# Retention-to-mix hand-over: SBUF layout of the early-loaded constants, the epsilon columns, the mix buffers, and the final waits on state stores

A Trainium2 kernel in raw Bass, reviewed for correctness before it was run.

## The reference

~~~python
import math
import jax, jax.numpy as jnp
from jax import lax
import numpy as np
D_MODEL = 1024
BATCH = 1
SEQ = 1024
DEPTH = 2
DEC_BATCH = 8
DEC_SEQ = 8
PAST_LEN = 8192
PAGE_SIZE = 128
N_MIXERS = 2
N_RET_LAYERS = (DEPTH + 1) // 2
N_SSM_LAYERS = DEPTH // 2
RET_HEADS = 4
RET_DK = D_MODEL // RET_HEADS
RET_DV = 2 * RET_DK
RET_VW = RET_HEADS * RET_DV
RET_IN = 2 * RET_HEADS * RET_DK + 2 * RET_VW
SSM_DINNER = 2 * D_MODEL
SSM_HEADDIM = 64
SSM_HEADS = SSM_DINNER // SSM_HEADDIM
SSM_GROUPS = 8
SSM_DSTATE = 128
SSM_CONV = 4
SSM_CONVDIM = SSM_DINNER + 2 * SSM_GROUPS * SSM_DSTATE
SSM_IN = 2 * SSM_DINNER + 2 * SSM_GROUPS * SSM_DSTATE + SSM_HEADS
CHUNK = 128
ROPE_BASE = 10000.0
EPS = 1e-6
kernel_name = "retnet_mamba2_interleaved_decode_step"
def _rms(x, axis=-1):
    xf = x.astype(jnp.float32)
    return xf * lax.rsqrt(jnp.mean(xf * xf, axis=axis, keepdims=True) + EPS)
def rmsnorm(x, g):
    return (_rms(x) * g.astype(jnp.float32)).astype(x.dtype)
def rope(x, pos):
    half = x.shape[-1] // 2
    freqs = ROPE_BASE ** (-jnp.arange(half, dtype=jnp.float32) / half)
    ang = pos.astype(jnp.float32)[:, None] * freqs[None, :]
    cos = jnp.cos(ang)[None, :, None, :]
    sin = jnp.sin(ang)[None, :, None, :]
    xf = x.astype(jnp.float32)
    x1, x2 = xf[..., :half], xf[..., half:]
    return jnp.concatenate([x1 * cos - x2 * sin, x1 * sin + x2 * cos], axis=-1).astype(x.dtype)
def chunked_linear_recurrence(q, k, v, log_a, s0):
    b, L, h, dk = q.shape
    dv = v.shape[-1]
    c = CHUNK if L % CHUNK == 0 else L
    n = L // c
    def to_chunks(t):
        return jnp.moveaxis(t.astype(jnp.float32).reshape((b, n, c) + t.shape[2:]), 1, 0)
    qs, ks, vs, las = to_chunks(q), to_chunks(k), to_chunks(v), to_chunks(log_a)
    mask = jnp.tril(jnp.ones((c, c), dtype=bool))
    def step(s, inp):
        qc, kc, vc, lac = inp
        cum = jnp.cumsum(lac, axis=1)
        cum_t = jnp.moveaxis(cum, 1, 2)
        diff = cum_t[..., :, None] - cum_t[..., None, :]
        decay = jnp.exp(jnp.where(mask, diff, -jnp.inf))
        scores = jnp.einsum('bihd,bjhd->bhij', qc, kc) * decay
        intra = jnp.einsum('bhij,bjhe->bihe', scores, vc)
        cross = jnp.einsum('bihd,bhde->bihe', qc, s) * jnp.exp(cum)[..., None]
        tail = jnp.exp(cum[:, -1:, :] - cum)
        s_new = jnp.exp(cum[:, -1, :])[..., None, None] * s + jnp.einsum('bjhd,bjh,bjhe->bhde', kc, tail, vc)
        return s_new, intra + cross
    s_fin, out = lax.scan(step, s0.astype(jnp.float32), (qs, ks, vs, las))
    out = jnp.moveaxis(out, 0, 1).reshape(b, L, h, dv)
    return out.astype(v.dtype), s_fin.astype(s0.dtype)
def retention_layer(h, s0, pos, w_in, head_norm, w_out):
    b, L, _ = h.shape
    proj = h @ w_in
    qk = RET_HEADS * RET_DK
    q = proj[..., :qk].reshape(b, L, RET_HEADS, RET_DK)
    k = proj[..., qk:2 * qk].reshape(b, L, RET_HEADS, RET_DK)
    v = proj[..., 2 * qk:2 * qk + RET_VW].reshape(b, L, RET_HEADS, RET_DV)
    gate = proj[..., 2 * qk + RET_VW:]
    q = rope(q, pos)
    k = rope(k, pos) * (RET_DK ** -0.5)
    log_gamma = jnp.log(1.0 - 2.0 ** (-5.0 - jnp.arange(RET_HEADS, dtype=jnp.float32)))
    log_a = jnp.broadcast_to(log_gamma, (b, L, RET_HEADS))
    o, s_new = chunked_linear_recurrence(q, k, v, log_a, s0)
    o = (_rms(o).reshape(b, L, RET_VW) * head_norm.astype(jnp.float32)).astype(h.dtype)
    return (o * jax.nn.silu(gate)) @ w_out, s_new
def ssd_layer(h, s0, conv0, w_in, conv_w, conv_b, dt_bias, a_log, d_skip, gate_norm, w_out):
    b, L, _ = h.shape
    proj = h @ w_in
    z = proj[..., :SSM_DINNER]
    xbc = proj[..., SSM_DINNER:SSM_DINNER + SSM_CONVDIM]
    dt_raw = proj[..., SSM_DINNER + SSM_CONVDIM:]
    xpad = jnp.concatenate([conv0.astype(xbc.dtype), xbc], axis=1)
    conv = conv_b
    for w in range(SSM_CONV):
        conv = conv + xpad[:, w:w + L] * conv_w[w]
    xbc_c = jax.nn.silu(conv)
    new_conv = xpad[:, L:]
    gn = SSM_GROUPS * SSM_DSTATE
    xs = xbc_c[..., :SSM_DINNER].reshape(b, L, SSM_HEADS, SSM_HEADDIM)
    rep = SSM_HEADS // SSM_GROUPS
    bm = jnp.repeat(xbc_c[..., SSM_DINNER:SSM_DINNER + gn].reshape(b, L, SSM_GROUPS, SSM_DSTATE), rep, axis=2)
    cm = jnp.repeat(xbc_c[..., SSM_DINNER + gn:].reshape(b, L, SSM_GROUPS, SSM_DSTATE), rep, axis=2)
    dt = jax.nn.softplus(dt_raw.astype(jnp.float32) + dt_bias.astype(jnp.float32))
    a = -jnp.exp(a_log.astype(jnp.float32))
    log_a = dt * a
    v = xs * dt[..., None].astype(xs.dtype)
    y, s_new = chunked_linear_recurrence(cm, bm, v, log_a, s0)
    y = (y + xs * d_skip[:, None]).reshape(b, L, SSM_DINNER)
    g = y * jax.nn.silu(z)
    g = _rms(g.reshape(b, L, SSM_GROUPS, SSM_DINNER // SSM_GROUPS)).reshape(b, L, SSM_DINNER)
    g = (g * gate_norm.astype(jnp.float32)).astype(h.dtype)
    return g @ w_out, new_conv
def trunk(x, ret_states, ssm_states, conv_states, pos, ret_norm, ret_w_in, ret_head_norm, ret_w_out,
          ssm_norm, ssm_w_in, ssm_conv_w, ssm_conv_b, ssm_dt_bias, ssm_a_log, ssm_d, ssm_gate_norm,
          ssm_w_out, final_norm):
    h = x
    ret_new, ssm_new, conv_new = [], [], []
    for i in range(DEPTH):
        j = i // N_MIXERS
        if i % N_MIXERS == 0:
            out, s = retention_layer(rmsnorm(h, ret_norm[j]), ret_states[j], pos,
                                     ret_w_in[j], ret_head_norm[j], ret_w_out[j])
            ret_new.append(s)
        else:
            out, s, cv = ssd_layer_full(rmsnorm(h, ssm_norm[j]), ssm_states[j], conv_states[j],
                                        ssm_w_in[j], ssm_conv_w[j], ssm_conv_b[j], ssm_dt_bias[j],
                                        ssm_a_log[j], ssm_d[j], ssm_gate_norm[j], ssm_w_out[j])
            ssm_new.append(s)
            conv_new.append(cv)
        h = h + out
    return rmsnorm(h, final_norm), jnp.stack(ret_new), jnp.stack(ssm_new), jnp.stack(conv_new)
def ssd_layer_full(h, s0, conv0, w_in, conv_w, conv_b, dt_bias, a_log, d_skip, gate_norm, w_out):
    b, L, _ = h.shape
    proj = h @ w_in
    z = proj[..., :SSM_DINNER]
    xbc = proj[..., SSM_DINNER:SSM_DINNER + SSM_CONVDIM]
    dt_raw = proj[..., SSM_DINNER + SSM_CONVDIM:]
    xpad = jnp.concatenate([conv0.astype(xbc.dtype), xbc], axis=1)
    conv = conv_b
    for w in range(SSM_CONV):
        conv = conv + xpad[:, w:w + L] * conv_w[w]
    xbc_c = jax.nn.silu(conv)
    new_conv = xpad[:, L:]
    gn = SSM_GROUPS * SSM_DSTATE
    rep = SSM_HEADS // SSM_GROUPS
    xs = xbc_c[..., :SSM_DINNER].reshape(b, L, SSM_HEADS, SSM_HEADDIM)
    bm = jnp.repeat(xbc_c[..., SSM_DINNER:SSM_DINNER + gn].reshape(b, L, SSM_GROUPS, SSM_DSTATE), rep, axis=2)
    cm = jnp.repeat(xbc_c[..., SSM_DINNER + gn:].reshape(b, L, SSM_GROUPS, SSM_DSTATE), rep, axis=2)
    dt = jax.nn.softplus(dt_raw.astype(jnp.float32) + dt_bias.astype(jnp.float32))
    log_a = dt * (-jnp.exp(a_log.astype(jnp.float32)))
    v = xs * dt[..., None].astype(xs.dtype)
    y, s_new = chunked_linear_recurrence(cm, bm, v, log_a, s0)
    y = (y + xs * d_skip[:, None]).reshape(b, L, SSM_DINNER)
    g = y * jax.nn.silu(z)
    g = _rms(g.reshape(b, L, SSM_GROUPS, SSM_DINNER // SSM_GROUPS)).reshape(b, L, SSM_DINNER)
    g = (g * gate_norm.astype(jnp.float32)).astype(h.dtype)
    return g @ w_out, s_new, new_conv
def setup_inputs(seed: int = 0) -> dict:
    key = jax.random.key(seed)
    ks = jax.random.split(key, 24)
    nr, ns = N_RET_LAYERS, N_SSM_LAYERS
    f32 = jnp.float32
    dt0 = jnp.exp(jax.random.uniform(ks[17], (ns, SSM_HEADS), f32) * (math.log(0.1) - math.log(0.001)) + math.log(0.001))
    return {
        "x_prompt": jax.random.normal(ks[0], (BATCH, SEQ, D_MODEL), f32),
        "x_sample": jax.random.normal(ks[1], (DEC_BATCH, DEC_SEQ, D_MODEL), f32),
        "state_ret": 0.1 * jax.random.normal(ks[2], (nr, DEC_BATCH, RET_HEADS, RET_DK, RET_DV), f32),
        "state_ssm": 0.1 * jax.random.normal(ks[3], (ns, DEC_BATCH, SSM_HEADS, SSM_DSTATE, SSM_HEADDIM), f32),
        "state_conv": jax.random.normal(ks[4], (ns, DEC_BATCH, SSM_CONV - 1, SSM_CONVDIM), f32),
        "ret_norm": 1.0 + 0.02 * jax.random.normal(ks[5], (nr, D_MODEL), f32),
        "ret_w_in": jax.random.normal(ks[6], (nr, D_MODEL, RET_IN), f32) * D_MODEL ** -0.5,
        "ret_head_norm": 1.0 + 0.02 * jax.random.normal(ks[7], (nr, RET_VW), f32),
        "ret_w_out": jax.random.normal(ks[8], (nr, RET_VW, D_MODEL), f32) * RET_VW ** -0.5,
        "ssm_norm": 1.0 + 0.02 * jax.random.normal(ks[9], (ns, D_MODEL), f32),
        "ssm_w_in": jax.random.normal(ks[10], (ns, D_MODEL, SSM_IN), f32) * D_MODEL ** -0.5,
        "ssm_conv_w": jax.random.normal(ks[11], (ns, SSM_CONV, SSM_CONVDIM), f32) * SSM_CONV ** -0.5,
        "ssm_conv_b": 0.01 * jax.random.normal(ks[12], (ns, SSM_CONVDIM), f32),
        "ssm_dt_bias": dt0 + jnp.log(-jnp.expm1(-dt0)),
        "ssm_a_log": jnp.log(jax.random.uniform(ks[13], (ns, SSM_HEADS), f32, 1.0, 16.0)),
        "ssm_d": 1.0 + 0.02 * jax.random.normal(ks[14], (ns, SSM_HEADS), f32),
        "ssm_gate_norm": 1.0 + 0.02 * jax.random.normal(ks[15], (ns, SSM_DINNER), f32),
        "ssm_w_out": jax.random.normal(ks[16], (ns, SSM_DINNER, D_MODEL), f32) * SSM_DINNER ** -0.5,
        "final_norm": 1.0 + 0.02 * jax.random.normal(ks[18], (D_MODEL,), f32),
    }
def reference(x_prompt, x_sample, state_ret, state_ssm, state_conv, ret_norm, ret_w_in, ret_head_norm,
              ret_w_out, ssm_norm, ssm_w_in, ssm_conv_w, ssm_conv_b, ssm_dt_bias, ssm_a_log, ssm_d,
              ssm_gate_norm, ssm_w_out, final_norm):
    weights = (ret_norm, ret_w_in, ret_head_norm, ret_w_out, ssm_norm, ssm_w_in, ssm_conv_w, ssm_conv_b,
               ssm_dt_bias, ssm_a_log, ssm_d, ssm_gate_norm, ssm_w_out, final_norm)
    bp = x_prompt.shape[0]
    dt = x_prompt.dtype
    ret0 = jnp.zeros((N_RET_LAYERS, bp, RET_HEADS, RET_DK, RET_DV), dt)
    ssm0 = jnp.zeros((N_SSM_LAYERS, bp, SSM_HEADS, SSM_DSTATE, SSM_HEADDIM), dt)
    conv0 = jnp.zeros((N_SSM_LAYERS, bp, SSM_CONV - 1, SSM_CONVDIM), dt)
    pos_p = jnp.arange(x_prompt.shape[1], dtype=jnp.int32)
    pos_s = PAST_LEN + jnp.arange(x_sample.shape[1], dtype=jnp.int32)
    y_prompt, ret_p, ssm_p, conv_p = trunk(x_prompt, ret0, ssm0, conv0, pos_p, *weights)
    y_sample, ret_s, ssm_s, conv_s = trunk(x_sample, state_ret, state_ssm, state_conv, pos_s, *weights)
    return (y_prompt, y_sample, ret_p, ret_s, ssm_p, ssm_s, conv_p, conv_s)
_drawn_inputs = setup_inputs
def setup_inputs(seed=0):
    import zlib
    import numpy as np
    out = dict(_drawn_inputs(seed))
    spreads = {}
    factors = {'ret_head_norm': 3.385,
     'ssm_conv_b': 3.686,
     'ssm_d': 7.986,
     'ssm_gate_norm': 4.233,
     'final_norm': 2.895}
    for name, (base, spread) in spreads.items():
        noise = np.random.default_rng([zlib.crc32(name.encode()), seed]).standard_normal(out[name].shape)
        drawn = base * np.exp(spread * noise) if base else spread * noise
        out[name] = __import__('jax').numpy.asarray(drawn.astype(out[name].dtype))
    for name, factor in factors.items():
        out[name] = (out[name] * factor).astype(out[name].dtype)
    return out
~~~

## The kernel before

This version read memory that it had not written, or went out of bounds:

~~~text
RuntimeError: Attempt to read data for sbuf tensor r_ident (id: 7) accessed memory that's potentially conflicting with
  - r_pairs (line 2440, 
~~~

Parts that the change does not touch are left out, as marked.

~~~python
import numpy as np
import concourse.bass as bass
from concourse import mybir
from contextlib import ExitStack
F32 = mybir.dt.float32
F32R = mybir.dt.float32r
ALU = mybir.AluOpType
ACT = mybir.ActivationFunctionType
P = 128
D = 1024
SEQ = 1024
DB, DS = 8, 8
NS = DB * DS
T = SEQ + NS
KD = D // P
BLK = 4
TB = T // BLK
BANK = 512
NCH = SEQ // P
RH, RDK, RDV = 4, 256, 512
RIN = 2 * RH * RDK + 2 * RH * RDV
INNER = 2 * D
KI = INNER // P
SG, SHG, SDS, SHD = 8, 4, 128, 64
SHEADS = SG * SHG
CONVDIM = INNER + 2 * SG * SDS
SIN = 2 * INNER + 2 * SG * SDS + SHEADS
TAP = 4
PAST = 8192
EPS = 1e-6
CINW = TAP - 1 + SEQ + DB * (TAP - 1 + DS)
CTAIL = (1 + DB) * (TAP - 1)
CROWS = TAP + 1 + DB * (TAP - 1)
B = 8
def shape_constants():
    half = RDK // 2
    freqs = (10000.0 ** (-np.arange(half) / half)).astype(np.float32)
    pos = np.concatenate([np.arange(SEQ), PAST + np.tile(np.arange(DS), DB)]).astype(np.float32)
# ... lines 39 to 58 left out
    return {
# ... lines 60 to 66 left out
        "seqcol": (t[:, None] // DS == np.arange(DB)[None, :]).astype(f),
        "least": np.where(i[:, None] <= i[None, :], -far, far).astype(f),
        "least_s": np.where(same & (t[:, None] <= t[None, :]), -far, far).astype(f),
        "upto": (i[:, None] <= i[None, :]).astype(f),
# ... lines 71 to 78 left out
def phase_heads(nc, sb, ps, sem, A, qk_out, vg_out, first_loads):
    PAIRS, KH, HT = RIN // P // 2, KD // 2, T // 2
    HB = HT // 2
    TILES = [(h, P * j, min(P, HT - P * j)) for h in range(2) for j in range((HT + P - 1) // P)]
    NT, NH = len(TILES), len(TILES) // 2
    XB, TP = 3, 3
    ORDER = (0, 1, 2, 3, 4, 5, 6)
# ... lines 86 to 89 left out
    SPLIT = (B11, B21, B22, T3, T1, T2, T4)
    ADDED = {T1: 1, T3: 2, T2: 3, T4: 4}
    SLOT, SLOT_1 = (0, 1, 2, 3, 0, 1, 2), (0, 0, 2, 1, 2, 3, 1)
    kinds = ["copy"] * (INNER // P // 2) + ["rope"] * (RH * RDK // P) + ["gate"] * (INNER // P // 2)
    ROPE = kinds.index("rope")
    COLS = {"copy": 2 * RH * RDK // P, "rope": -2 * ROPE, "gate": 0}
    w_v = A["ret_w_in"][0, :, :].rearrange("(k p) n -> p k n", p=P)
    sample = A["x_sample"].rearrange("b s d -> (b s) d")
    with ExitStack() as ctx:
# ... lines 99 to 106 left out
        ident = sb(ctx, "x1ident", [P, P], F32)
        ms, eps = sb(ctx, "x1ms", [P, NT], F32), sb(ctx, "x1eps", [P, 1], F32)
        with ExitStack() as c:
            sb(c, "room_w1", [P, 4, KH, P], F32)
# ... lines 111 to 163 left out
        with nc.Block() as block:
# ... lines 165 to 328 left out
            def _(act):
# ... lines 330 to 343 left out
                def roots(t):
# ... lines 345 to 348 left out
                    act.wait_ge(squared, t + 1)
                    nc.scalar.activation(m, m, ACT.Ln, bias=eps[0:w, 0:1], scale=1.0 / D).then_inc(log, 1)
                    act.wait_ge(log, t + 1)
                    nc.scalar.activation(m, m, ACT.Exp, scale=-0.5).then_inc(root, 1)
# ... lines 353 to 369 left out
                def tanh(u, s, n, tile, half, there):
                    Q = 4 * u - 4 * kinds.index("gate") + n
# ... lines 372 to 435 left out
            def _(dve):
# ... lines 437 to 568 left out
                def pair(v, s, kind, prev, first, last):
# ... lines 570 to 598 left out
                    if kind == "gate":
                        gate(u, s, 2, 0, 1)
                nc.vector.memset(eps[:, :], EPS).then_inc(eps_in, 1)
                dma_wait(dve, gain_in, 1)
                for t in range(NT + 1):
# ... lines 604 to 629 left out
def phase_retention(nc, sb, ps, sem, A, O, qk_in, vg_in, g_dram, ss_dram, weights, spare, first_loads, next_tile, stale):
    NV = RDV // P
    NK = RDK // P
    STEPS = RH * NCH
    with ExitStack() as ctx:
        SL = first_loads.SL
# ... lines 636 to 642 left out
        S = sb(ctx, "r_S", [P, NK, RDV], F32)
# ... lines 644 to 667 left out
        chunk_in, early, consts = first_loads.chunk_in, first_loads.early, first_loads.consts
        state_in, state_out = ([sem(f"r_{n}{i}") for i in range(2)] for n in ("sin", "stored"))
        g_out, ss_out = ([sem(f"r_{n}{i}") for i in range(3)] for n in ("g_out", "ss_out"))
        (rows_out, zeroed, paired, samples_in, gates_in, S_out, k_t, v_t, sc_mm, k_ev, v_ev, sc_ev, q_dec, q_hi, q_own,
         y_mm, squared, sq_half, sq_sum, gated, ss_mm, ss_ev, st_mm, st_add, s_high, s_low, cr_mm, cr_ev, k_own, halves,
         sb_mm, sb_add) = (sem("r_" + n) for n in (
             "rows_out", "zeroed", "paired", "samples_in", "gates_in", "S_out", "k_t", "v_t", "sc_mm", "k_ev", "v_ev",
             "sc_ev", "q_dec", "q_hi", "q_own", "y_mm", "squared", "sq_half", "sq_sum", "gated", "ss_mm", "ss_ev", "st_mm",
             "st_add", "s_high", "s_low", "cr_mm", "cr_ev", "k_own", "halves", "sb_mm", "sb_add"))
        OWN = NS // DB
# ... lines 678 to 700 left out
        with nc.Block() as block:
            @block.sync
            def _(sp):
# ... lines 704 to 745 left out
                for x in stale:
                    sp.sem_clear(x)
                for t in range(STEPS):
                    h, c = divmod(t, NCH)
                    if t >= 2:
                        load_state(t)
                    if c == 1 and h:
                        store_sums(t - 1)
                        store_samples(h - 1)
                        load_gates(h)
                    if t + SL < STEPS:
                        load_chunk(t + SL)
                    if h == RH - 1:
                        if c == 0:
                            weights.load_gain(sp)
                        for k in range(2 * c, 2 * c + 2):
                            weights.load(sp, k)
                    store_gated(t)
                    if t == STEPS - 3:
                        n = (RH - 1) * (NCH // 2) + 1
                        dma_wait(sp, g_out[0], n)
                        dma_wait(sp, ss_out[0], n)
                        next_tile.load(sp)
                    if c == 1 and h:
                        store_sample_sums(h - 1)
                    elif t:
                        store_sums(t - 1)
                    if c == 2 and h + 1 < RH:
                        load_samples(h + 1)
                store_sums(STEPS - 1)
                store_samples(RH - 1)
                store_sample_sums(RH - 1)
                for i in range(3):
                    n = RH * (1 if i == 2 else NCH // 2)
                    next_tile.unfinished += [(g_out[i], n), (ss_out[i], n)]
                next_tile.unfinished += [(state_out[0], STEPS // 2), (state_out[1], STEPS // 2), (S_out, RH)]
            @block.tensor
            def _(pe):
                dma_wait(pe, early, 3)
                def turn(n, sums, kT_in, vT_in):
                    wait(pe, v_ev, n)
                    for k in range(NV):
                        last = nc.tensor.transpose(v_ps[:, k * P:(k + 1) * P], vT_in(k), ident[:, :])
                    last.then_inc(v_t, 1)
                    wait(pe, k_ev, n)
                    wait(pe, sc_ev, n)
                    wait(pe, ss_ev, sums)
                    for k in range(NK):
                        last = nc.tensor.transpose(k_ps[:, k * P:(k + 1) * P], kT_in(k), ident[:, :])
                    last.then_inc(k_t, 1)
                def turn_chunk(t, sums):
                    loaded(pe, t)
                    turn(chunk_turn(t), sums, lambda k: qk[:, t % SL, NK + k, :], lambda k: vg[:, t % SL, k, :])
                def turn_samples(h, sums):
                    dma_wait(pe, samples_in, 5 * (h + 1))
                    turn(samples_turn(h), sums, lambda k: kks[:, k, :, :].rearrange("p a t -> p (a t)"),
                         lambda k: vvs[:, k, :, :].rearrange("p a t -> p (a t)"))
                def scores(n, sums, qT_in, kT_in, r):
                    pe.wait_ge(k_ev, n + 1)
                    wait(pe, sc_ev, n)
                    wait(pe, ss_ev, sums)
                    for k in range(NK):
                        last = nc.tensor.matmul(sc_ps[0:r, 0:r], kT_in[:, k, :], qT_in[:, k, :],
                                                start=(k == 0), stop=(k == NK - 1))
                    last.then_inc(sc_mm, 1)
                def chunk_scores(t, sums):
                    scores(chunk_turn(t), sums, qk[:, t % SL, 0:NK, :], qk[:, t % SL, NK:2 * NK, :], P)
# ... lines 813 to 875 left out
                sums = 0
                for t in range(STEPS):
                    h, c = divmod(t, NCH)
                    following = t + 1 < STEPS
                    if c == 1 and h:
                        sample_rows(h - 1)
# ... lines 882 to 896 left out
                    if c == 0:
# ... lines 898 to 901 left out
                        scores(samples_turn(h), sums, qs, kks[:, :, 0, :], NS)
                sample(STEPS - 1)
                squares(chunk_y(STEPS - 1), P, 9 * RH, 9 * RH)
                sample_rows(RH - 1)
                squares(samples_y(RH - 1), NS, 9 * RH, 9 * RH)
            @block.scalar
            def _(act):
# ... lines 909 to 961 left out
                def store_sample(x):
                    act.wait_ge(sb_add, x + 1)
                    act.dma_start(head_rows(O["ret_sample"][:, x % NCH], x // NCH), s_out[:, x % 2, :, :]).then_inc(state_out[x % 2], 16)
                def store_state(h):
                    act.wait_ge(st_add, NCH * (h + 1))
                    act.dma_start(head_rows(O["ret_prompt"][:, 0], h), S[:, :, :]).then_inc(S_out, 16)
                nc.scalar.preload_act_table_set("natural_log_exp_and_others")
                prepare(0)
                dma_wait(act, consts, 3)
                act.wait_ge(zeroed, 2)
                for t in range(STEPS):
                    h, c = divmod(t, NCH)
                    following = t + 1 < STEPS
                    if c == 0 and h:
                        store_state(h - 1)
# ... lines 977 to 981 left out
                        prepare(t + 1)
                    if c == 1:
                        own(t - 1)
                    if t:
                        state_high(t - 1)
                    if c == 1 and h:
                        take_sample_sums(h - 1)
                    elif t:
                        take_sums(t - 1)
                    if t >= 2:
                        store_sample(t - 2)
                    square(chunk_y(t), P)
                    if c == 0:
                        if h:
                            take_cross(h - 1)
                            take_sums(t)
                        samples_by_tokens(h)
                        queries_high(h)
                    if 0 < c < NCH - 1 and h == RH - 1:
                        for k in range(2 * c - 2, 2 * c):
                            weights.high(act, k)
                store_state(RH - 1)
                own(STEPS - 1)
                state_high(STEPS - 1)
                store_sample(STEPS - 2)
                next_tile.roots(act)
                take_cross(RH - 1)
                take_sums(STEPS - 1)
                square(samples_y(RH - 1), NS)
                store_sample(STEPS - 1)
                take_sample_sums(RH - 1)
            @block.gpsimd
            def _(pool):
                dma_wait(pool, consts, 3)
                def add_squares(m, r):
                    pool.wait_ge(squared, m + 1)
                    nc.gpsimd.tensor_tensor(sq[:, 0:NV // 2, 0:r], sq[:, 0:NV // 2, 0:r], sq[:, NV // 2:NV, 0:r],
                                            ALU.add).then_inc(sq_half, 1)
                    pool.wait_ge(sq_half, m + 1)
                    nc.gpsimd.tensor_tensor(sq[:, 0, 0:r], sq[:, 0, 0:r], sq[:, 1, 0:r], ALU.add).then_inc(sq_sum, 1)
                def prepare(t):
                    h, c = divmod(t, NCH)
                    if c:
                        loaded(pool, t)
                        if t >= 2:
                            pool.wait_ge(y_mm, chunk_y(t - 2) + 1)
                        nc.gpsimd.tensor_tensor(qd[:, t % 2, :, :], qk[:, t % SL, 0:NK, :],
                                                rq[:, h:h + 1, :].to_broadcast([P, NK, P]), ALU.mult).then_inc(q_dec, 1)
                def queries_low(h):
                    pool.wait_ge(q_hi, h + 1)
                    for lo, hi, src in zip(spread(NS), spread(0), by_sequence()):
                        last = nc.gpsimd.tensor_tensor(lo, src, hi, ALU.subtract)
                    last.then_inc(q_own, 1)
                nc.gpsimd.memset(vlo[NS:P, :].bitcast(F32), 0.0).then_inc(zeroed, 1)
                pool.wait_ge(zeroed, 1)
                nc.gpsimd.memset(qm[:, :, :].bitcast(F32), 0.0).then_inc(zeroed, 1)
                pool.wait_ge(zeroed, 2)
                for t in range(STEPS):
                    h, c = divmod(t, NCH)
                    if c == 1 and h:
                        add_squares(samples_y(h - 1), NS)
                    if t + 1 < STEPS:
                        prepare(t + 1)
                    add_squares(chunk_y(t), P)
# ... lines 1046 to 1049 left out
            def _(dve):
# ... lines 1051 to 1068 left out
                def sample_state(x):
                    dve.wait_ge(sb_mm, x + 1)
                    if x >= 2:
                        dma_wait(dve, state_out[x % 2], x // 2)
                    nc.vector.scalar_tensor_tensor(s_out[:, x % 2, :, :], s_in[:, x % 2, :, :], rcol[:, x // NCH, 3:4],
                                                   sb_ps[:, :, :], ALU.mult, ALU.add).then_inc(sb_add, 1)
# ... lines 1075 to 1077 left out
                def first_state(t):
                    dve.wait_ge(st_mm, t + 1)
                    if t:
                        dma_wait(dve, S_out, t // NCH)
                    nc.vector.tensor_copy(S[:, :, :], st_ps[:, :, :]).then_inc(st_add, 1)
                def next_state(t):
# ... lines 1084 to 1088 left out
                def sample_halves(h):
# ... lines 1090 to 1093 left out
                    nc.vector.tensor_tensor(kts[NS:P, :], ktf, kts[NS:P, :], ALU.subtract).then_inc(halves, 1)
                next_tile.constants(dve)
                chunk_decay(0)
                nc.vector.tensor_tensor(pairs[:, :], ident[:, 0:NS], ident[:, NS:P], ALU.add).then_inc(paired, 1)
                dma_wait(dve, consts, 3)
                for t in range(STEPS):
                    h, c = divmod(t, NCH)
                    if t >= 2:
# ... lines 1102 to 1108 left out
                    gate(t)
                    if t + 1 < STEPS:
                        chunk_decay(t + 1)
                    if c == 0:
# ... lines 1113 to 1115 left out
                    if 0 < c < NCH - 1 and h == RH - 1:
                        for k in range(2 * c - 2, 2 * c):
                            weights.low(dve, k)
                sample_state(STEPS - 2)
                state_low(STEPS - 1)
                next_tile.scale_all(dve)
                sample_state(STEPS - 1)
                gate_samples(RH - 1)
def phase_ssd(nc, sb, ps, sem, A, O, room, xn_dram, params, rows_dram, dtail, lnb, etot, etot_s, g_dram, ss_dram, weights, stale):
    W = SHG * SHD
    NX = W // P
    NT6, NU = 2 + 2 * NX, (2 + 2 * NX) * BLK
    PW = CINW - (TAP - 1)
    CT = CONVDIM // P
    H, NT = SHEADS, NCH + 1
    per = CT // 2
    EARLY = 2 * BLK
    XS, ZS = 2, 2 + NX
    w_v = A["ssm_w_in"][0, :, :].rearrange("(k p) n -> p k n", p=P)
    with ExitStack() as ctx:
        SL = 4
        DH = 2
# ... lines 1138 to 1142 left out
        dcol = sb(ctx, "s_dcol", [P, KI], F32)
        least = sb(ctx, "s_least", [P, P], F32)
        least_s = sb(ctx, "s_least_s", [NS, NS], F32)
        seqcol = sb(ctx, "s_seqcol", [NS, DB], F32)
# ... lines 1147 to 1199 left out
        OWN = NS // DB
# ... lines 1201 to 1235 left out
        with nc.Block() as block:
            @block.sync
            def _(sp):
# ... lines 1239 to 1313 left out
                load_weights(0, 3)
                sp.dma_start(least[:, :], A["least"]).then_inc(early, 16)
                d_v = A["ssm_d"][0, :].rearrange("(t i) -> i t", i=P // SHD)
                for i in range(P // SHD):
# ... lines 1318 to 1529 left out
            def _(act):
# ... lines 1531 to 1727 left out
                for i in range(EARLY):
                    S = early_unit(i)
# ... lines 1730 to 1880 left out
            def _(dve):
# ... lines 1882 to 1928 left out
                def chunk_mask(g, c):
                    dve.wait_ge(*loaded(g, c))
                    dve.wait_ge(q["y_mm"], 9 * g + (c - 1 if c >= 2 else c - 2) + B)
                    mask(g, c, cr[:, c % SL, :, :], dec[:, c % 2, :, :], least[:, :])
                def decay_scores(g, c, dst):
                    n, r = prep(g, c), width(c)
# ... lines 1935 to 2058 left out
                for S in range(EARLY, NU):
                    if S == EARLY:
                        finish(0, 0, 0)
                        continue
                    project(0, S, 0)
                    if S == EARLY + 5:
                        steps_by_tokens()
                    if S == EARLY + 7:
                        running_sums()
                    if S == EARLY + 9:
                        step_factors()
                steps_over(dve)
                dma_wait(dve, early, 1)
                chunk_mask(0, 0)
                decay_scores(0, 0, dec[:, 0, :, :])
                dma_wait(dve, consts, 4)
                dve.wait_ge(zeroed, 8)
                group(0, 0)
                with dve.Fori(0, 2) as i:
                    group(2 * i + 1, 1)
                    group(2 * i + 2, 0)
                group(5, 1)
                group(6, 0, beyond=False)
                group(7, 1, more=False)
class Weights:
    pass
class FirstLoads:
    pass
def first_loads_of(nc, sb, A, qk_in, vg_in):
    NK, NV, SL = RDK // P, RDV // P, 4
    with ExitStack() as c:
        sb(c, "room_first", [P, 2 * KI * D + KI + 2 + 1536], F32)
        ident, ones = sb(c, "r_ident", [P, P], F32), sb(c, "r_ones", [P, P], F32)
        rdec, rq = sb(c, "r_dec", [P, RH, P + NS], F32), sb(c, "r_rq", [P, RH, P], F32)
        rcol, seqcol = sb(c, "r_col", [P, RH, 8], F32), sb(c, "r_seqcol", [P, DB], F32)
        qk, vg = sb(c, "r_qk", [P, SL, 2 * NK, P], F32), sb(c, "r_vg", [P, SL, 2 * NV, P], F32)
    chunk_in = [nc.alloc_semaphore(name=f"r_in{i}") for i in range(SL)]
    early, consts = (nc.alloc_semaphore(name="r_" + n) for n in ("early", "consts"))
    def constants(sp):
        for dst, src in ((ident, A["ident"]), (rdec, A["rdec"].rearrange("h p n -> p h n"))):
            sp.dma_start(dst[:], src).then_inc(early, 16)
        sp.dma_start(rcol[:, :, 0:5], A["rcol"].rearrange("h p n -> p h n")).then_inc(early, 16)
        for dst, src in ((rq, A["rq"].rearrange("h p n -> p h n")), (ones, A["ones"]), (seqcol, A["seqcol_twice"])):
            sp.dma_start(dst[:], src).then_inc(consts, 16)
    def chunk(sp, t):
        h, c = divmod(t, NCH)
        for dst, src in ((qk[:, t % SL, 0:NK, :], qk_in[0][h]), (qk[:, t % SL, NK:2 * NK, :], qk_in[0][RH + h]),
                         (vg[:, t % SL, :, :], vg_in[0][h])):
            sp.dma_start(dst, src[c]).then_inc(chunk_in[t % SL], 16)
    parts = FirstLoads()
    parts.SL, parts.words = SL, SL * (2 * NK + 2 * NV) * P + 2 * P + RH * (2 * P + NS) + RH * 8 + DB
    parts.tiles, parts.chunk_in, parts.early, parts.consts = (qk, vg, ident, ones, rdec, rq, rcol, seqcol), chunk_in, early, consts
    parts.constants, parts.chunk = constants, chunk
    return parts
def split_weights(nc, sem, tag, w, gain, hn, raw, whi, wlo):
    w_in = [sem(f"{tag}w_in{k}") for k in range(KI)]
    hn_in, high_done, low_done = sem(tag + "hn_in"), sem(tag + "w_high"), sem(tag + "w_low")
    def load_gain(eng):
        eng.dma_start(hn[:, :], gain.rearrange("(k p) -> p k", p=P), allow_slow_non_contiguous=True).then_inc(hn_in, 16)
    def load(eng, k):
        eng.dma_start(raw[:, k, :], w[k * P:(k + 1) * P, :]).then_inc(w_in[k], 16)
    def high(act, k):
        if k == 0:
# ... lines 2122 to 2136 left out
def first_tile_of(nc, sb, tag, before_it, NG, scale, eps, eps_g, g_dram, ss_dram):
    PARTS, KP = 4, KI // 4
# ... lines 2139 to 2144 left out
    g_in = [nc.alloc_semaphore(name=f"{tag}g_in0{i}") for i in range(PARTS)]
    ss_in, ready, g_log, g_root, scaled = (nc.alloc_semaphore(name=tag + x) for x in (
# ... lines 2147 to 2151 left out
    def constants(dve):
        nc.vector.memset(eps[:, :], EPS).then_inc(ready, 1)
        nc.vector.memset(eps_g[:, :], 4 * EPS).then_inc(ready, 1)
    def roots(act):
        act.wait_ge(ready, 2)
        dma_wait(act, ss_in, 1)
        for i in range(PARTS):
            v = ri[:, 0, i * n:(i + 1) * n, :]
            nc.scalar.activation(v, v, ACT.Ln, bias=eps_g[:, 0:1], scale=scale).then_inc(g_log, 1)
            act.wait_ge(g_log, i + 1)
            nc.scalar.activation(v, v, ACT.Exp, scale=-0.5).then_inc(g_root, 1)
# ... lines 2163 to 2165 left out
            dve.wait_ge(g_root, i + 1)
            v = gr[:, 0, i * KP:(i + 1) * KP, :].rearrange("p (g e) t -> p g e t", g=n)
            by = ri[:, 0, i * n:(i + 1) * n, :].unsqueeze(2).to_broadcast([P, n, per, P])
            nc.vector.tensor_tensor(v, v, by, ALU.mult).then_inc(scaled, 1)
    first = FirstTile()
    first.gr, first.ri, first.before_it, first.g_in, first.ss_in = gr, ri, before_it, g_in, ss_in
    first.ready, first.g_log, first.g_root, first.scaled = ready, g_log, g_root, scaled
    first.load, first.constants, first.roots, first.scale_all = load, constants, roots, scale_all
    first.sems = g_in + [ss_in, ready, g_log, g_root, scaled]
    first.unfinished = []
    return first
def phase_mix(nc, sb, ps, sem, tag, A, whi, wlo, NG, scale, eps, eps_g, g_dram, ss_dram, resid, gain, stale, h_dram=None,
              turned_dram=None, y=None, first=None, weights=None):
    NT, PARTS, KP = NCH + 1, 4, KI // 4
    LATE = 4
    per = KI // NG
    tiles = [0, NCH] + list(range(1, NCH))
    SAMPLE = 1
    rows = [P if x < NCH else NS for x in tiles]
    halves = [slice(i * BANK, (i + 1) * BANK) for i in range(D // BANK)]
    with ExitStack() as ctx:
        h, gB = sb(ctx, tag + "h", [P, 2, D], F32), sb(ctx, tag + "gB", [P, D], F32)
        if first is not None:
            sb(ctx, tag + "room", [P, first.before_it - 3 * D], F32)
            sb(ctx, tag + "over_ri", [P, 2, NG, P], F32)
        stacked = sb(ctx, tag + "stacked", [P, D], F32)
        if first is not None:
            sb(ctx, tag + "over_gr", [P, 2, KI, P], F32)
            gr, ri = first.gr, first.ri
        else:
            gr, ri = sb(ctx, tag + "gr", [P, 2, KI, P], F32), sb(ctx, tag + "ri", [P, 2, NG, P], F32)
        ghi, glo = sb(ctx, tag + "ghi", [P, 2, KI, P], F32R), sb(ctx, tag + "glo", [P, 2, KI, P], F32R)
        xn = sb(ctx, tag + "xn", [P, 2, D], F32)
        xT = sb(ctx, tag + "xT", [P, 2, KD, P], F32) if turned_dram is not None else None
        ident = sb(ctx, tag + "ident", [P, P], F32)
        ms = sb(ctx, tag + "ms", [P, NT], F32)
        pairs = sb(ctx, tag + "pairs", [P, NS], F32)
        acc = ps(ctx, tag + "acc", [P, 2, D])
        pt = ps(ctx, tag + "pt", [P, 2, KD * P])
        if first is not None:
            g_in = [first.g_in, [sem(f"{tag}g_in1{i}") for i in range(PARTS)]]
            ss_in = [first.ss_in, sem(tag + "ss_in1")]
            ready, g_log, g_root, scaled = first.ready, first.g_log, first.g_root, first.scaled
        else:
            g_in = [[sem(f"{tag}g_in{s}{i}") for i in range(PARTS)] for s in range(2)]
            ss_in = [sem(f"{tag}ss_in{s}") for s in range(2)]
            ready, g_log, g_root, scaled = (sem(tag + n) for n in ("ready", "g_log", "g_root", "scaled"))
        res_in, h_out, x_out = ([sem(f"{tag}{n}{s}") for s in range(2)] for n in ("res_in", "h_out", "x_out"))
        consts, hi_done, lo_done, mm, added, squared, log, root, normed, turned, xT_done, paired, copied, summed = (
            sem(tag + n) for n in ("consts", "hi_done", "lo_done", "mm", "added", "squared", "log", "root", "normed",
                                   "turned", "xT_done", "paired", "copied", "summed"))
        def part(t, i):
            return PARTS * t + i + 1
        def ks(i):
            return slice(i * KP, (i + 1) * KP)
        def gs(i):
            return slice(i * NG // PARTS, (i + 1) * NG // PARTS)
        with nc.Block() as block:
            @block.sync
            def _(sp):
                def load_part(t, i):
                    if t >= 2:
                        sp.wait_ge(lo_done, part(t - 2, i))
                    sp.dma_start(gr[:, t % 2, ks(i), 0:rows[t]], (g_dram[1] if t == SAMPLE else g_dram[0][tiles[t]])[:, ks(i), :]
                                 ).then_inc(g_in[t % 2][i], 16)
# ... lines 2231 to 2252 left out
                for t in range(2):
                    if t == 1 and first is not None:
                        for done, n in first.unfinished:
                            dma_wait(sp, done, n)
                    if t == 1 or first is None:
# ... lines 2258 to 2280 left out
            def _(pe):
                def sample_products(k):
                    for x, wt, n in ((ghi[:, SAMPLE, k, 0:NS], wlo, NS), (ghi[:, SAMPLE, k, :], whi, P))[::-1 if k == 0 else 1]:
                        for cols in halves:
                            last = nc.tensor.matmul(acc[0:n, SAMPLE, cols], x, wt[:, k, cols],
# ... lines 2286 to 2293 left out
                def products(t, k):
                    if t == SAMPLE:
                        return sample_products(k)
                    r = rows[t]
                    for j, (x, wt) in enumerate(((ghi, whi), (ghi, wlo), (glo, whi))):
                        for cols in halves:
                            last = nc.tensor.matmul(acc[0:r, t % 2, cols], x[:, t % 2, k, 0:r], wt[:, k, cols],
# ... lines 2301 to 2331 left out
            def _(act):
                if first is None:
                    nc.scalar.preload_act_table_set("natural_log_exp_and_others")
                def group_roots(t):
                    dma_wait(act, ss_in[t % 2], t // 2 + 1)
                    for i in range(PARTS):
                        v = ri[:, t % 2, gs(i), 0:rows[t]]
                        nc.scalar.activation(v, v, ACT.Ln, bias=eps_g[:, 0:1], scale=scale).then_inc(g_log, 1)
                        act.wait_ge(g_log, part(t, i))
                        nc.scalar.activation(v, v, ACT.Exp, scale=-0.5).then_inc(g_root, 1)
                def high(t, i):
# ... lines 2343 to 2345 left out
                    v = (slice(None), t % 2, ks(i), slice(0, rows[t]))
                    nc.scalar.activation(ghi[v], gr[v], ACT.Copy).then_inc(hi_done, 1)
                act.wait_ge(ready, 2)
                for t in range(2):
# ... lines 2350 to 2356 left out
                for t in range(NT):
# ... lines 2358 to 2371 left out
                    act.wait_ge(squared, t + 1)
                    nc.scalar.activation(ms[0:r, t:t + 1], ms[0:r, t:t + 1], ACT.Ln, bias=eps[0:r, 0:1],
                                         scale=1.0 / D).then_inc(log, 1)
                    act.wait_ge(log, t + 1)
# ... lines 2376 to 2386 left out
            def _(dve):
# ... lines 2388 to 2394 left out
                def low(t, i):
                    dve.wait_ge(hi_done, part(t, i))
                    v = (slice(None), t % 2, ks(i), slice(0, rows[t]))
                    dst = ghi[:, t % 2, ks(i), NS:P] if t == SAMPLE else glo[v]
                    nc.vector.tensor_tensor(dst, gr[v], ghi[v], ALU.subtract).then_inc(lo_done, 1)
                if first is None:
                    nc.vector.memset(eps[:, :], EPS).then_inc(ready, 1)
                    nc.vector.memset(eps_g[:, :], 4 * EPS).then_inc(ready, 1)
                for t in range(2):
                    for i in range(PARTS):
# ... lines 2405 to 2429 left out
_INS = ["x_prompt", "x_sample", "state_ret", "state_ssm", "state_conv", "ret_norm", "ret_w_in", "ret_head_norm",
        "ret_w_out", "ssm_norm", "ssm_w_in", "ssm_conv_w", "ssm_conv_b", "ssm_dt_bias", "ssm_a_log", "ssm_d",
        "ssm_gate_norm", "ssm_w_out", "final_norm"]
_OUTS = [("y_prompt", (1, SEQ, D)), ("y_sample", (DB, DS, D)),
# ... lines 2434 to 2436 left out
def program(nc, A, O):
    with ExitStack() as top:
        def sb(ctx, name, shape, dt):
            return ctx.enter_context(nc.sbuf_tensor(name, shape, dt))
        def ps(ctx, name, shape):
            return ctx.enter_context(nc.psum_tensor(name, shape, F32))
        in_use = []
        def sem(name):
            in_use.append(nc.alloc_semaphore(name=name))
            return in_use[-1]
        def finished():
            stale = list(in_use)
            in_use.clear()
            return stale
        def release(stale):
            for x in stale:
                nc.release_semaphore(x)
        def scratch(name, shape):
            return nc.dram_tensor(name, shape, F32, kind="Internal").ap()
        h1_dram, xn_dram = scratch("h1", (T, D)), scratch("xn2T", (D, T))
        g1_dram, g2_dram = ((scratch(x, (NCH, P, KI, P)), scratch(x + "s", (P, KI, NS))) for x in ("g1T", "g2T"))
        ss1_dram, ss2_dram = scratch("ss1", (RH, T)), scratch("ss2", (SG, T))
        NK, NV = RDK // P, RDV // P
        qk_dram = scratch("ret_qk", (2 * RH, NCH, P, NK, P)), scratch("ret_qks", (2 * RH, P, NK, NS))
        vg_dram = scratch("ret_vg", (RH, NCH, P, 2 * NV, P)), scratch("ret_vgs", (RH, P, 2 * NV, NS))
        first_loads = first_loads_of(nc, sb, A, qk_dram, vg_dram)
        phase_heads(nc, sb, ps, sem, A, qk_dram, vg_dram, first_loads)
        def tokens(prompt, sample):
            return lambda t: prompt[0, P * t:P * t + P, :] if t < NCH else sample.rearrange("b s d -> (b s) d")
        with ExitStack() as c:
            whi = sb(c, "w2hi", [P, KI, D], F32R)
            with ExitStack() as c1:
                raw = sb(c1, "w2raw", [P, KI, D], F32)
            wlo = sb(c, "w2lo", [P, KI, D], F32R)
            hn = sb(c, "hn2", [P, KI], F32)
            eps, eps_g = sb(c, "p2eps", [P, 1], F32), sb(c, "p2eps_g", [P, 1], F32)
            before = finished()
            in_use.extend(first_loads.chunk_in + [first_loads.early, first_loads.consts])
            weights = split_weights(nc, sem, "w2", A["ret_w_out"][0, :, :], A["ret_head_norm"][0, :], hn, raw, whi, wlo)
            next_tile = first_tile_of(nc, sb, "p2", 1536 + first_loads.words - 4 * (2 * NK + 2 * NV) * P, RH, 4.0 / RDV,
                                      eps, eps_g, g1_dram, ss1_dram)
            phase_retention(nc, sb, ps, sem, A, O, qk_dram, vg_dram, g1_dram, ss1_dram, weights, whi[:, KI - 2:KI, :],
                            first_loads, next_tile, before)
            release(before)
            before = [x for x in finished() if x not in weights.sems]
            in_use.extend(weights.sems + next_tile.sems)
            phase_mix(nc, sb, ps, sem, "p2", A, whi, wlo, RH, 4.0 / RDV, eps, eps_g, g1_dram, ss1_dram,
                      tokens(A["x_prompt"], A["x_sample"]), A["ssm_norm"][0, :], before, h_dram=h1_dram, turned_dram=xn_dram,
                      first=next_tile, weights=weights)
        release(before)
        rows_dram = scratch("sums", (SHEADS, T))
        with ExitStack() as keep:
            dtail, lnb = (sb(keep, x, [P, NCH + 1, SHEADS], F32) for x in ("dtail", "lnb"))
            etot = sb(keep, "etot", [P, NCH, SHEADS], F32)
            etot_s = sb(keep, "etot_s", [P, DB, SHEADS], F32)
            steps = (dtail, lnb, etot, etot_s)
            params = sb(keep, "params", [P, CONVDIM // P, CROWS], F32)
            hn = sb(keep, "hn4", [P, KI], F32)
            eps, eps_g = sb(keep, "p4eps", [P, 1], F32), sb(keep, "p4eps_g", [P, 1], F32)
            with ExitStack() as c:
                hi, lo = sb(c, "xn2hi", [P, KD, T], F32R), sb(c, "xn2lo", [P, KD, T], F32R)
                zw = (2 + 2 * (SHG * SHD // P)) * CINW
                shared = (hi, lo, sb(c, "p3raw", [P, 2, KD, P], F32), sb(c, "p3whi", [P, 2, KD, P], F32R),
                          sb(c, "p3wlo", [P, 2, KD, P], F32R), sb(c, "p3mid", [P, 2, CINW], F32), sb(c, "p3th", [P, CINW], F32),
                          sb(c, "p3zb0", [P, zw // CINW, CINW], F32))
            with ExitStack() as c:
                whi = sb(c, "w4hi", [P, KI, D], F32R)
                with ExitStack() as c1:
                    raw = sb(c1, "w4raw", [P, KI, D], F32)
                wlo = sb(c, "w4lo", [P, KI, D], F32R)
                before = finished()
                weights = split_weights(nc, sem, "w4", A["ssm_w_out"][0, :, :], A["ssm_gate_norm"][0, :], hn, raw, whi, wlo)
                with ExitStack() as c1:
                    sb(c1, "room_rest", [P, 2 * KD * T + 6 * KD * P + 3 * CINW + zw - 2 * KI * D], F32)
                    phase_ssd(nc, sb, ps, sem, A, O, shared, xn_dram, params, rows_dram, *steps, g2_dram, ss2_dram, weights, before)
                release(before)
                phase_mix(nc, sb, ps, sem, "p4", A, whi, wlo, SG, 1.0 / (INNER // SG), eps, eps_g, g2_dram, ss2_dram,
                          lambda t: h1_dram[P * t:min(P * t + P, T), :], A["final_norm"], [],
                          y=tokens(O["y_prompt"], O["y_sample"]))
def kernel(**inputs):
    import concourse.bacc as bacc
    from concourse.bass_utils import run_bass_kernel_spmd
    nc = bacc.Bacc("TRN2", target_bir_lowering=False, num_devices=1, dynamic_dma_scratch_size=4096)
    arrays = {f"in_{n}": np.ascontiguousarray(inputs[n]) for n in _INS}
    A = {n: nc.dram_tensor(f"in_{n}", arrays[f"in_{n}"].shape, F32, kind="ExternalInput").ap() for n in _INS}
    for n, a in shape_constants().items():
        arrays[f"const_{n}"] = a
        A[n] = nc.dram_tensor(f"const_{n}", a.shape, F32, kind="ExternalInput").ap()
    O = {n: nc.dram_tensor(f"out_{n}", s, F32, kind="ExternalOutput").ap() for n, s in _OUTS}
    program(nc, A, O)
# ... lines 2527 to 2529 left out
~~~

## The change

The tiles loaded ahead for the retention phase (`r_ident` through `r_vg`) must sit at the same addresses as the hole that retention leaves for them. Two `[P, 1]` epsilon tensors each took a padded slot, so they are packed into one eight-word tensor, and `room_first` counts the same eight words. In the mix phase `xn` now precedes `glo`, so that buffers written early in tile 0 do not lie over memory from which retention stores are still leaving. The waits for the prompt state and for the even sample states move to the end of the scalar engine's retention program, and only the odd slot stays in `next_tile.unfinished`.

~~~diff
--- before.py
+++ after.py
@@ -777,9 +777,9 @@
                 store_sample_sums(RH - 1)
                 for i in range(3):
                     n = RH * (1 if i == 2 else NCH // 2)
                     next_tile.unfinished += [(g_out[i], n), (ss_out[i], n)]
-                next_tile.unfinished += [(state_out[0], STEPS // 2), (state_out[1], STEPS // 2), (S_out, RH)]
+                next_tile.unfinished += [(state_out[1], STEPS // 2)]
             @block.tensor
             def _(pe):
                 dma_wait(pe, early, 3)
                 def turn(n, sums, kT_in, vT_in):
@@ -1009,8 +1009,10 @@
                 take_sums(STEPS - 1)
                 square(samples_y(RH - 1), NS)
                 store_sample(STEPS - 1)
                 take_sample_sums(RH - 1)
+                dma_wait(act, state_out[0], STEPS // 2)
+                dma_wait(act, S_out, RH)
             @block.gpsimd
             def _(pool):
                 dma_wait(pool, consts, 3)
                 def add_squares(m, r):
@@ -2086,9 +2088,9 @@
     pass
 def first_loads_of(nc, sb, A, qk_in, vg_in):
     NK, NV, SL = RDK // P, RDV // P, 4
     with ExitStack() as c:
-        sb(c, "room_first", [P, 2 * KI * D + KI + 2 + 1536], F32)
+        sb(c, "room_first", [P, 2 * KI * D + KI + 8 + 1536], F32)
         ident, ones = sb(c, "r_ident", [P, P], F32), sb(c, "r_ones", [P, P], F32)
         rdec, rq = sb(c, "r_dec", [P, RH, P + NS], F32), sb(c, "r_rq", [P, RH, P], F32)
         rcol, seqcol = sb(c, "r_col", [P, RH, 8], F32), sb(c, "r_seqcol", [P, DB], F32)
         qk, vg = sb(c, "r_qk", [P, SL, 2 * NK, P], F32), sb(c, "r_vg", [P, SL, 2 * NV, P], F32)
@@ -2193,10 +2195,11 @@
             sb(ctx, tag + "over_gr", [P, 2, KI, P], F32)
             gr, ri = first.gr, first.ri
         else:
             gr, ri = sb(ctx, tag + "gr", [P, 2, KI, P], F32), sb(ctx, tag + "ri", [P, 2, NG, P], F32)
-        ghi, glo = sb(ctx, tag + "ghi", [P, 2, KI, P], F32R), sb(ctx, tag + "glo", [P, 2, KI, P], F32R)
+        ghi = sb(ctx, tag + "ghi", [P, 2, KI, P], F32R)
         xn = sb(ctx, tag + "xn", [P, 2, D], F32)
+        glo = sb(ctx, tag + "glo", [P, 2, KI, P], F32R)
         xT = sb(ctx, tag + "xT", [P, 2, KD, P], F32) if turned_dram is not None else None
         ident = sb(ctx, tag + "ident", [P, P], F32)
         ms = sb(ctx, tag + "ms", [P, NT], F32)
         pairs = sb(ctx, tag + "pairs", [P, NS], F32)
@@ -2468,9 +2471,10 @@
             with ExitStack() as c1:
                 raw = sb(c1, "w2raw", [P, KI, D], F32)
             wlo = sb(c, "w2lo", [P, KI, D], F32R)
             hn = sb(c, "hn2", [P, KI], F32)
-            eps, eps_g = sb(c, "p2eps", [P, 1], F32), sb(c, "p2eps_g", [P, 1], F32)
+            least = sb(c, "p2least", [P, 8], F32)
+            eps, eps_g = least[:, 0:1], least[:, 1:2]
             before = finished()
             in_use.extend(first_loads.chunk_in + [first_loads.early, first_loads.consts])
             weights = split_weights(nc, sem, "w2", A["ret_w_out"][0, :, :], A["ret_head_norm"][0, :], hn, raw, whi, wlo)
             next_tile = first_tile_of(nc, sb, "p2", 1536 + first_loads.words - 4 * (2 * NK + 2 * NV) * P, RH, 4.0 / RDV,
@@ -2491,9 +2495,10 @@
             etot_s = sb(keep, "etot_s", [P, DB, SHEADS], F32)
             steps = (dtail, lnb, etot, etot_s)
             params = sb(keep, "params", [P, CONVDIM // P, CROWS], F32)
             hn = sb(keep, "hn4", [P, KI], F32)
-            eps, eps_g = sb(keep, "p4eps", [P, 1], F32), sb(keep, "p4eps_g", [P, 1], F32)
+            least = sb(keep, "p4least", [P, 8], F32)
+            eps, eps_g = least[:, 0:1], least[:, 1:2]
             with ExitStack() as c:
                 hi, lo = sb(c, "xn2hi", [P, KD, T], F32R), sb(c, "xn2lo", [P, KD, T], F32R)
                 zw = (2 + 2 * (SHG * SHD // P)) * CINW
                 shared = (hi, lo, sb(c, "p3raw", [P, 2, KD, P], F32), sb(c, "p3whi", [P, 2, KD, P], F32R),
~~~

## The check

The check is the build for the chip, then a run in the instruction-level simulator with its race detector on. The run must end, and the outputs must be finite and agree with the reference within bounds. The ways it can end:

A. it passes
B. a data race: two accesses to the same memory (SBUF, PSUM or DRAM) that nothing orders, a PSUM bank conflict among them
C. a semaphore race: a wait that different increments can meet, or an increment or clear that is not ordered with a wait and can change what the wait sees
D. deadlock or hang: instructions wait on each other for ever, whether the build finds the cycle, the simulator stops, or the run times out
E. NaN or inf turns up in an output or on the way
F. wrong values: finite, but they differ from the reference by more than the check allows
G. a read of memory that was never written or still holds another tile's data, or an access out of bounds
H. the build refuses the kernel: no space, an operand or instruction that the hardware rules do not allow, or a check of the builder such as low-precision accumulation
I. the chip stops the program with an error

## The review, before the run

**Address match, the earlier failure.** The numbers fit a 32-byte (8-word) slot granularity.
- Before, `room_first` was 32768+16+2+1536 = 34322 words, rounded to 34328.
- The real prefix was 32768+16+8+8+1536 = 34336, because `p2eps` and `p2eps_g` each took eight words.
- The last tile ahead of the hole therefore covered the first eight words of `r_ident`, which fits the report naming `r_pairs`.
- Now both sides are 32768+16+8+1536 = 34328. `r_ident` does not move, so the part of the run that already worked keeps its addresses. Retention's own tiles move down eight words.

**Hole size.** `first_loads.words` is 6144+256+1280+32+8 = 7720, and every member is a multiple of eight words. There are 1576 words ahead of `r_qk`.
- `before_it` is 1536+7720-6144 = 3112.
- In the mix, `h` and `gB` take 3072 and the room takes 40, also 3112. `over_ri` plus `stacked` is 2048, the size of `r_qk`, and `over_gr` is 4096, the size of `r_vg`. Safe.

**Epsilon views.** `eps = least[:, 0:1]` and `eps_g = least[:, 1:2]` are used only as `eps[:, :]`, `eps_g[:, :]`, `eps[0:r, 0:1]` and `eps_g[:, 0:1]`, which are legal slices of a slice. Both memsets increment `ready`, and readers wait for 2. The other six columns are never read. Four-byte alignment holds.

**Moved waits.** `store_sample(x)` increments `state_out[x % 2]`. Even x from 0 to 30 give 16 stores, which equals `STEPS // 2`.
- `store_state` runs for heads 0 to 2 in the loop and head 3 after it, which equals `RH`.
- All these DMAs are issued by the scalar engine earlier in its own program, so the new waits cannot deadlock.
- Later clears of these semaphores through `stale` come in the next block, after the wait.

**DMAs still in flight at the boundary.** The stores among these are the last `state_out[1]` store (x = 31) and the late `g_out` and `ss_out` stores. Sync waits on them only at `if t == 1 and first is not None`.
- Anything the mix writes for tile 0 before that wait must not lie on their sources. Early writers include `high(0, i)` into `ghi` slot 0 and `low(0, i)` into `glo` slot 0.
- Counting from the end of `least`: `ghi` is 9256..13352, `xn` is 13352..15400, and `glo` is 15400..19496. Previously `glo` slot 0 was at 13352..15400.
- If `r_S` directly follows the hole and `s_out` follows it, then `r_S` and `s_out` slot 0 fill `ghi` slot 0 exactly. That is what the scalar engine now waits for. `s_out` slot 1 would then lie under `ghi` slot 1, written only after tile 1's loads, which sync issues after the wait.
- `xn` slot 0 is written late, after products and residual add. It is safe if the residual or constant load it waits on follows sync's `unfinished` waits.
- The retention tile list and the rest of the sync program are not shown, so this is inference. This is the place that deserves the least trust: a gated or sums staging buffer under 15400..17448 would be a race.

**Later phases.** `p4least` shifts the fourth-phase layout by eight words, and both `shared` and the `w4` tensors start after it.
- `room_rest` is 819 words, padded to 824, which ends at 33592. `p3zb0` ends at 33594.
- Those two words are the tail of a `CINW`-wide row in the z group. `PW` is three narrower, so they are probably not accessed. The relation is not changed here.
- In p4 the swap of `xn` and `glo` keeps the total size. Roughly 55.5k words fit in the partition.

**Numerics, PSUM, engine rules.** No arithmetic, matmul grouping or bank assignment changes. Semaphore counts other than the moved waits are untouched.

**Chances.** A 0.62, B 0.16, C 0.03, D 0.02, E 0.01, F 0.03, G 0.10, H 0.02, I 0.01.

Forecast: A

## The result

The version passed the check. It also gave the right result on a Trainium2 chip.

## Why

The edits can be checked by arithmetic and program order as far as the printed lines go. The run decides only for the version as a whole. Addresses below assume that every SBUF tensor is rounded up to eight words (32 bytes) per partition. No message shown states that rule for `nc.sbuf_tensor`; it is inferred because it reproduces the earlier error and the later pass.

**The tiles loaded early.** `first_loads_of` allocates them behind a placeholder, and retention must place its own tensors around them.
- Before, the placeholder was 32768+16+2+1536 = 34322 words, rounded to 34328.
- The real prefix held `whi` and `wlo` (32768), `hn2` (16), two epsilon tensors of eight words each, and 1536 words of retention tiles, taking the 1536 in the code as their size. That is 34336.
- The prefix overran `r_ident` by eight words. The message that `r_ident` conflicts with `r_pairs` fits, although the line that allocates `r_pairs` is left out.
- Now `least = sb(c, "p2least", [P, 8], F32)` takes eight words for both columns, so the prefix is 34328, and the placeholder is 34328 as well.

The packing closes the gap. By the same rule the old `KI + 2` would still round to 34328, so `+ 8` makes the count explicit rather than moving anything. The slip to fear is the reverse: `+ 8` with two separate epsilon tensors leaves 34328 against 34336, and the overlap stays (not run).

**The state stores under the mix tiles.** The scalar engine issues the stores from `S` and `s_out`, and the mix reuses that part of SBUF.
- `dma_wait(act, state_out[0], STEPS // 2)` asks for 16 completions. Even x from 0 to 30 make 16 stores.
- `dma_wait(act, S_out, RH)` asks for four. `store_state` runs for heads 0, 1 and 2 in the loop and for head 3 after it.
- Every one of these stores stands earlier in the same program, so the waits can be met. A larger count would never be reached (not run).
- `high` writes `ghi` on the scalar engine itself, so its own program order puts the waits first. `low` starts with `dve.wait_ge(hi_done, part(t, i))`, so the vector writes of `glo`, and of the sample tile's columns `NS:P` of `ghi`, follow as well.

**The odd slot.** `state_out[1]` stays in `next_tile.unfinished` with 16 completions. Sync waits for the list under `if t == 1 and first is not None`, ahead of the lines under `if t == 1 or first is None:`, which are left out and should hold tile 1's loads. If `r_S` follows the hole and `s_out` follows `r_S`, then `r_S` and slot 0 of `s_out` fill `ghi` slot 0, and slot 1 of `s_out` falls under `ghi` slot 1, which tile 1 writes. Dropping the entry would then allow `ghi` slot 1 to be written during the last store (not run).

**The swap of `xn` and `glo`.** It moves `glo` slot 0 from 13352..15400 to 15400..17448, counted from the end of `least`. The sum of the two sizes is the same, so the swap moves nothing after them.

**Hole sizes in the mix.** `before_it` is 1536+7720-6144 = 3112. `over_ri` plus `stacked` is 2048 words, the size of `r_qk`, and `over_gr` is 4096, the size of `r_vg`.

**What is not settled.** The earlier run left out both the new waits and the swap, but it stopped at the `r_ident` overlap, so no run shows whether either was needed. The retention tensors under `xn` and `glo`, and the place of the residual load among sync's waits, lie in lines left out.

## On a chip

This version also gave the right result on a Trainium2 chip, but a right result there does not prove the order of accesses: an early overwrite of a store's source may simply not happen in the timing of that run. The Trainium skill, page "DMA: Bandwidth & Descriptors", says that only the full semaphore count shows that a transfer's data has landed. For the state stores the code waits for full totals, and `sample_state` waits for a slot's earlier store before it refills the slot.

## The review in hindsight

The forecast was right. The deciding step was to count both prefixes under one rounding rule, which reproduced the eight-word overlap of the earlier error and showed it gone: "Now both sides are 32768+16+8+1536 = 34328." Matching the two moved waits against the stores (16 and `RH`) closed the deadlock suspicion.

The review also had the placeholder at 34328 in both versions and said that `r_ident` does not move, from which it follows that packing the epsilon columns, not the new constant, removes the overlap. One point could have been tighter. The review listed `high(0, i)` and `low(0, i)` as early writers without saying that `low` waits on `hi_done`, which puts the `glo` writes behind the scalar engine's new waits too. This does not change the result.

Its open doubt, a staging buffer under 15400..17448, could not be settled from the lines printed, and it said so.

## What to carry to other kernels

When two allocation stacks must agree on an address, count both with the allocator's rounding. Two tiny tensors can each cost a padded slot, so a sum of raw sizes can fall short. When a wait moves between engines, recount the increments behind it, and check that the engine which writes the memory next is the one waiting or is ordered after it. A later phase that reuses SBUF must also be ordered after every outgoing DMA from that memory, and a wait on such a DMA's semaphore must be for its full count, since the Trainium skill's DMA page says that a smaller count does not show which bytes have landed.
